# A change to a kernel

A Trainium2 kernel in Tile. Each change is traced through the code before it is run; then its result is given, and at the end why.

## The inputs

From the reference program:

~~~python
D_MODEL = 2048
BATCH = 1
SEQ = 256
DEPTH = 1
FOX_HEADS = 8
FOX_HEAD_DIM = 128
FOX_WIDTH = FOX_HEADS * FOX_HEAD_DIM
NSA_HEADS = 8
NSA_KV_GROUPS = 2
NSA_HPG = NSA_HEADS // NSA_KV_GROUPS
NSA_QK_DIM = 192
NSA_V_DIM = 128
NSA_WIDTH = NSA_HEADS * NSA_V_DIM
CMP_BLOCK = 32
CMP_STRIDE = 16
CMP_HIDDEN = 256
SEL_BLOCK = 64
SEL_TOPK = 16
SEL_LOCAL = 2
FORCE_SCORE = 1.0e4
WINDOW = 512
Q_BLOCK = 128
SEL_Q_CHUNK = 32
KV_K = NSA_KV_GROUPS * NSA_QK_DIM
KV_V = NSA_KV_GROUPS * NSA_V_DIM
D_FF = -(-(8 * D_MODEL) // (3 * 256)) * 256
RMS_EPS = 1e-6
IN_SPLITS = (FOX_WIDTH, FOX_WIDTH, FOX_WIDTH, FOX_HEADS,
             NSA_HEADS * NSA_QK_DIM, KV_K, KV_V, KV_K, KV_V, KV_K, KV_V,
             3 * NSA_HEADS, D_MODEL, D_MODEL)
D_IN = sum(IN_SPLITS)
kernel_name = "hybrid_fox_nsa_gated_parallel_block"
_drawn_inputs = setup_inputs
def setup_inputs(seed: int = 0) -> dict:
    key = jax.random.key(seed)
    ks = jax.random.split(key, 24)
    f32 = jnp.float32
    L = DEPTH
    def nrm(k, shape, fan_in):
        return jax.random.normal(k, shape, f32) * fan_in ** -0.5
    def gain(k, shape):
        return 1.0 + 0.02 * jax.random.normal(k, shape, f32)
    return {
        "x": jax.random.normal(ks[0], (BATCH, SEQ, D_MODEL), f32),
        "norm_attn": gain(ks[1], (L, D_MODEL)),
        "w_in": nrm(ks[2], (L, D_MODEL, D_IN), D_MODEL),
        "fox_f_bias": 3.0 + 0.1 * jax.random.normal(ks[3], (L, FOX_HEADS), f32),
        "fox_q_gain": gain(ks[4], (L, FOX_HEAD_DIM)),
        "fox_k_gain": gain(ks[5], (L, FOX_HEAD_DIM)),
        "nsa_q_gain": gain(ks[6], (L, NSA_QK_DIM)),
        "nsa_kc_gain": gain(ks[7], (L, NSA_QK_DIM)),
        "nsa_ks_gain": gain(ks[8], (L, NSA_QK_DIM)),
        "nsa_kw_gain": gain(ks[9], (L, NSA_QK_DIM)),
        "cmp_pe_k": 0.02 * jax.random.normal(ks[10], (L, CMP_BLOCK, NSA_QK_DIM), f32),
        "cmp_w1_k": nrm(ks[11], (L, CMP_BLOCK * NSA_QK_DIM, CMP_HIDDEN), CMP_BLOCK * NSA_QK_DIM),
        "cmp_w2_k": nrm(ks[12], (L, CMP_HIDDEN, NSA_QK_DIM), CMP_HIDDEN),
        "cmp_pe_v": 0.02 * jax.random.normal(ks[13], (L, CMP_BLOCK, NSA_V_DIM), f32),
        "cmp_w1_v": nrm(ks[14], (L, CMP_BLOCK * NSA_V_DIM, CMP_HIDDEN), CMP_BLOCK * NSA_V_DIM),
        "cmp_w2_v": nrm(ks[15], (L, CMP_HIDDEN, NSA_V_DIM), CMP_HIDDEN),
        "w_up_fox": nrm(ks[16], (L, FOX_WIDTH, D_MODEL), FOX_WIDTH),
        "w_up_nsa": nrm(ks[17], (L, NSA_WIDTH, D_MODEL), NSA_WIDTH),
        "w_out": nrm(ks[18], (L, D_MODEL, D_MODEL), D_MODEL),
        "norm_ffn": gain(ks[19], (L, D_MODEL)),
        "w_ffn_gate": nrm(ks[20], (L, D_MODEL, D_FF), D_MODEL),
        "w_ffn_up": nrm(ks[21], (L, D_MODEL, D_FF), D_MODEL),
        "w_ffn_down": nrm(ks[22], (L, D_FF, D_MODEL), D_FF),
    }
def setup_inputs(seed=0):
    import zlib
    import numpy as np
    out = dict(_drawn_inputs(seed))
    spreads = {}
    factors = {'norm_attn': 6.419,
     'fox_f_bias': 4.567,
     'fox_q_gain': 8.0,
     'fox_k_gain': 8.0,
     'nsa_q_gain': 8.0,
     'nsa_kc_gain': 8.0,
     'nsa_ks_gain': 8.0,
     'nsa_kw_gain': 8.0,
     'cmp_pe_k': 8.0,
     'cmp_pe_v': 43.274,
     'norm_ffn': 4.047}
    for name, (base, spread) in spreads.items():
        noise = np.random.default_rng([zlib.crc32(name.encode()), seed]).standard_normal(out[name].shape)
        drawn = base * np.exp(spread * noise) if base else spread * noise
        out[name] = __import__('jax').numpy.asarray(drawn.astype(out[name].dtype))
    for name, factor in factors.items():
        out[name] = (out[name] * factor).astype(out[name].dtype)
    return out
~~~

## The kernel

This version passes the check below. Parts that the changes do not touch are left out, as marked.

~~~python
from contextlib import ExitStack
import concourse.bass as bass
import concourse.tile as tile
from concourse import mybir
from concourse.masks import make_identity
from concourse._compat import with_exitstack
F32 = mybir.dt.float32
F32R = mybir.dt.float32r
AF = mybir.ActivationFunctionType
ALU = mybir.AluOpType
AX = mybir.AxisListType
P = 128
D = 2048
KB = D // P
T = 256
NT = T // P
DFF = 5632
EPS = 1e-6
NEG = -1.0e30
FH, FD = 8, 128
NH, DK, DV = 8, 192, 128
NCB, STRIDE, CBLK, CHID = 15, 16, 32, 256
OFF_FQ, OFF_FK, OFF_FV, OFF_FL, OFF_NQ = 0, 1024, 2048, 3072, 3080
OFF_KC, OFF_VC, OFF_KS, OFF_VS, OFF_KW, OFF_VW = 4616, 5000, 5256, 5640, 5896, 6280
OFF_NG, OFF_GA, OFF_GB = 6536, 6560, 8608
RAW_BUFS, SPLIT_BUFS = 5, 4
LOAD_AHEAD, SPLIT_AHEAD = 8, 3
class Chunk:
    hold = False
    def __init__(self, src, nkb, n, mm, pre=None, done=None, need=None):
        self.src, self.nkb, self.n, self.mm = src, nkb, n, mm
        self.pre, self.done, self.need = pre, done, need
        self.raw = self.hi = self.lo = None
class Task:
    def __init__(self, gen):
        self.gen, self.wait, self.over = gen, 0, False
    def step(self):
        try:
            self.wait = next(self.gen) or 1
        except StopIteration:
            self.over = True
@with_exitstack
def hybrid_block(ctx: ExitStack, tc: tile.TileContext, x, norm_attn, w_in, fox_f_bias,
# ... lines 44 to 49 left out
     w_up_fox, w_up_nsa, w_out, norm_ffn, w_ffn_gate, w_ffn_up, w_ffn_down, out) = (
# ... lines 51 to 55 left out
    keep = ctx.enter_context(tc.tile_pool(name="keep", bufs=1))
    left = ctx.enter_context(ExitStack())
    ypool = ctx.enter_context(tc.tile_pool(name="ypool", bufs=4, side="right"))
    right = ctx.enter_context(ExitStack())
    mpool = right.enter_context(tc.tile_pool(name="mpool", bufs=4, side="right"))
    xpool = right.enter_context(tc.tile_pool(name="xpool", bufs=4, side="right"))
    wstack = ctx.enter_context(ExitStack())
    wpool = wstack.enter_context(tc.tile_pool(name="wpool", bufs=1, side="right"))
    const = left.enter_context(tc.tile_pool(name="const", bufs=1))
    work = left.enter_context(tc.tile_pool(name="work", bufs=1))
    dram = ctx.enter_context(tc.tile_pool(name="dram", bufs=1, space=bass.MemoryType.DRAM))
    psum = ctx.enter_context(tc.tile_pool(name="psum", bufs=1, space=bass.MemoryType.PSUM))
    ctx.enter_context(tc.manual_schedule())
    uid = [0]
    def nm(s):
        uid[0] += 1
        return f"{s}_{uid[0]}"
    def u8(pool, shape, dt=F32):
        return pool.tile(shape, dt, tag="u8", name=nm("u8"), bufs=4)
    def wk(shape, tag, bufs, dt=F32):
        pool = keep if tag in ("qs", "sm") else work
        return pool.tile(shape, dt, tag=tag, name=nm(tag), bufs=bufs)
    def bank(tag):
        tag = "acc" if tag == "acc" else "m"
        return psum.tile([P, 512], F32, tag=tag, name=nm(tag), bufs=4)
    xin = [u8(mpool, [P, D]) for _ in range(NT)]
    def load_x(c0, c1):
        for t in range(NT):
            nc.sync.dma_start(xin[t][:, c0:c1], x[t * P:(t + 1) * P, c0:c1])
    vec = work.tile([46, P], F32, tag="pt", name="vec", bufs=2)
    nc.vector.memset(vec, 0.0)
    pek = work.tile([16, 384], F32, tag="p3", name="pek", bufs=2)
    pev = work.tile([32, P], F32, tag="p3", name="pev", bufs=2)
    fbias = const.tile([P, FH], F32, name="fbias")
    def load_vectors():
        nc.sync.dma_start(vec[16:32, :], norm_ffn.rearrange("(k p) -> k p", p=P))
        row = lambda a: a.rearrange("(o p) -> o p", o=1)
        nc.sync.dma_start(vec[32:33, :], row(fox_q_gain))
        nc.sync.dma_start(vec[33:34, :], row(fox_k_gain))
        for j, g in enumerate((nsa_q_gain, nsa_kc_gain, nsa_ks_gain, nsa_kw_gain)):
            nc.sync.dma_start(vec[34 + j:35 + j, :], row(g[0:P]))
            for o in (0, DK - P):
                nc.sync.dma_start(vec[38 + j:39 + j, o:o + DK - P], row(g[P:DK]))
        nc.sync.dma_start(pek, cmp_pe_k.rearrange("(j i) d -> j (i d)", i=2))
        nc.sync.dma_start(pev, cmp_pe_v)
        nc.sync.dma_start(fbias, fox_f_bias.partition_broadcast(P))
    vna = work.tile([16, P], F32, tag="pt", name="vna", bufs=2)
    nc.scalar.dma_start(vna, norm_attn.rearrange("(k p) -> k p", p=P))
    ident = keep.tile([P, P], F32, name="ident")
# ... lines 105 to 107 left out
    def spawn(gen):
        tk = Task(gen)
        tasks.append(tk)
        return tk
    def finish(tk):
        while not tk.over:
            tk.step()
        if tk in tasks:
            tasks.remove(tk)
    def slot():
        left = 2
        for tk in list(tasks):
            if tk.over:
                continue
            tk.wait -= 1
            if tk.wait <= 0 and left:
                tk.step()
                left -= 1
        tasks[:] = [tk for tk in tasks if not tk.over]
    def load(ch):
        ch.raw = wpool.tile([P, 1024], F32, tag="raw", name=nm("raw"), bufs=RAW_BUFS)
        eng = nc.scalar if ch is stream[0] else nc.sync
        raw, c = ch.raw[:, :ch.nkb * ch.n].rearrange("p (k n) -> p k n", k=ch.nkb), 0
        for src in ch.src:
            w = src.shape[-1]
            eng.dma_start(raw[:, :, c:c + w], src.rearrange("(k p) n -> p k n", p=P))
            c += w
        if ch is stream[0]:
            warm = wk([P, 16], "sm", 11)
            nc.scalar.activation(warm[:, 0:1], ident[:, 0:1], AF.Exp)
    def split(ch):
        m = ch.nkb * ch.n
        ch.hl = wpool.tile([P, 2, 1024], F32R, tag="hl", name=nm("hl"), bufs=SPLIT_BUFS)
        hi, lo = ch.hl[:, 0], ch.hl[:, 1]
        nc.scalar.activation(hi[:, :m], ch.raw[:, :m], AF.Copy)
        nc.vector.tensor_tensor(lo[:, :m], ch.raw[:, :m], hi[:, :m].bitcast(F32), op=ALU.subtract)
        ch.hi = hi[:, :m].rearrange("p (k n) -> p k n", k=ch.nkb)
        ch.lo = lo[:, :m].rearrange("p (k n) -> p k n", k=ch.nkb)
    def gemm(src, cols, nkb, stat, done, need=None, sizes=None):
# ... lines 147 to 150 left out
        for w in sizes or [2] * (nkb // 2):
            kb0, kb1 = kb1, kb1 + w
            first, last = kb0 == 0, kb1 == nkb
            def pre(first=first):
                if first:
                    accs.extend(bank("acc") for _ in range(NT))
            def mm(ch, kb0=kb0, w=w, first=first, last=last):
                def one(t, j):
                    kb = kb0 + j
                    h, l = stat(kb, t, 0), stat(kb, t, 1)
                    o = accs[t][:, :n]
                    nc.tensor.matmul(o, h, ch.hi[:, j], start=first and j == 0, stop=False)
                    nc.tensor.matmul(o, h, ch.lo[:, j], start=False, stop=False)
                    nc.tensor.matmul(o, l, ch.hi[:, j], start=False, stop=last and j == w - 1)
                if last:
                    for t in range(NT):
                        for j in range(w):
                            one(t, j)
                else:
                    for j in range(w):
                        for t in range(NT):
                            one(t, j)
            fin = (lambda: done(accs)) if last else None
            nd = (lambda kb0=kb0: need(kb0)) if need else None
            res.append(Chunk([src[kb0 * P:kb1 * P, c:c + m] for c, m in cols], w, n, mm, pre, fin, nd))
        return res
    vecT = keep.tile([P, 46 + 48 + 32], F32, name="vecT")
    VA, VF, VQ, VK, VNA, VNB, VPK, VPV = 0, 16, 32, 33, 34, 38, 46, 94
    base = const.tile([P, 542], F32, name="base")
    maskF = const.tile([P, 384], F32, name="maskF")
    cvalid = const.tile([P, NH], F32, name="cvalid")
    tri = const.tile([P, 256], F32, name="tri")
    slope = [2.0 ** -(h + 1) for h in range(NH)]
    nhalf = keep.tile([P, 16], F32, name="nhalf")
    nc.gpsimd.memset(nhalf, -0.5)
    rx = keep.tile([P, NT], F32, name="rx")
    rh = keep.tile([P, NT], F32, name="rh")
    def constants():
        for o, n, b, st_ in ((0, P, 0, 1), (P, T, -P, 1), (384, P, 0, 1), (512, NCB, CBLK - 1, STRIDE),
                             (527, NCB, CBLK - 1 - P, STRIDE)):
            d = base[:, o:o + n]
            nc.gpsimd.iota(d, pattern=[[st_, n]], base=b, channel_multiplier=-1,
                           allow_small_or_imprecise_dtypes=True)
            nc.gpsimd.affine_select(out=d, in_=d, pattern=[[-st_, n]], compare_op=ALU.is_ge, fill=NEG,
                                    base=-b, channel_multiplier=1)
        nc.gpsimd.memset(maskF, 0.0)
        for o, t, n in ((0, 0, P), (P, 1, T)):
            d = maskF[:, o:o + n]
            nc.gpsimd.affine_select(out=d, in_=d, pattern=[[-1, n]], compare_op=ALU.is_ge, fill=NEG,
                                    base=t * P, channel_multiplier=1)
        nc.gpsimd.memset(cvalid, 1.0)
        nc.gpsimd.affine_select(out=cvalid, in_=cvalid, pattern=[[0, NH]], compare_op=ALU.is_ge, fill=0.0,
                                base=-(CBLK - 1), channel_multiplier=1)
        nc.gpsimd.memset(tri, 1.0)
        nc.gpsimd.affine_select(out=tri[:, 0:P], in_=tri[:, 0:P], pattern=[[1, P]],
                                compare_op=ALU.is_ge, fill=0.0, base=0, channel_multiplier=-1)
    def awake(n):
        tp = bank("tp")
        for _ in range(n):
            nc.tensor.matmul(tp[:, 0:P], ident, ident, start=True, stop=True)
    awake(5)
    tp = bank("tp")
    nc.tensor.transpose(tp[:, 0:16], vna, ident[:16, :16])
    nc.vector.tensor_copy(vecT[:, 0:16], tp[:, 0:16])
    awake(3)
    def vectors():
        tp = bank("tp")
        nc.tensor.transpose(tp[:, 0:46], vec[0:46, :], ident[:46, :46])
        for y in range(3):
            nc.tensor.transpose(tp[:, VPK + 16 * y:VPK + 16 * y + 16], pek[:, y * P:(y + 1) * P], ident[:16, :16])
        nc.tensor.transpose(tp[:, VPV:VPV + 32], pev, ident[:32, :32])
        nc.vector.tensor_copy(vecT[:, 16:126], tp[:, 16:126])
    def stat_of(tiles):
        return lambda kb, t, part: tiles[kb // 4][:, part, kb % 4, t * P:(t + 1) * P]
    def transpose_gain(dst, srcs, q, gcol, ks=range(4)):
        for k in ks:
            b = bank("tp")[:, :T]
            c = q * 512 + k * P
            for t in range(NT):
                nc.tensor.transpose(b[:, t * P:(t + 1) * P], srcs[t][:, c:c + P], ident)
            g = vecT[:, gcol + q * 4 + k:gcol + q * 4 + k + 1]
            nc.scalar.activation(dst[:, 0, k], b, AF.Copy, scale=g)
            nc.vector.scalar_tensor_tensor(dst[:, 1, k], b, g, dst[:, 0, k].bitcast(F32),
                                           op0=ALU.mult, op1=ALU.subtract)
    def transpose_plain(dst, srcs):
        for t in range(NT):
            b = bank("tp")
            for j in range(4):
                nc.tensor.transpose(b[:, j * P:(j + 1) * P], srcs[t][:, j * P:(j + 1) * P], ident)
            b3 = b.rearrange("p (k c) -> p k c", k=4)
            hi = dst[:, 0, :, t * P:(t + 1) * P]
            nc.scalar.activation(hi, b3, AF.Copy)
            nc.vector.tensor_tensor(dst[:, 1, :, t * P:(t + 1) * P], b3, hi.bitcast(F32), op=ALU.subtract)
            yield 1
    def rstd_from(dst, ssq, n):
        w = ssq.shape[-1]
        v = wk([P, 16], "sm", 11)
        nc.vector.tensor_scalar(v[:, :w], ssq, 1.0 / n, EPS, op0=ALU.mult, op1=ALU.add)
        nc.gpsimd.tensor_tensor(dst, v[:, :w], nhalf[:, :w], op=ALU.pow)
    def row_ssq(dst, src):
        junk = wk([P, 512], "qs", 4)
        nc.scalar.activation(junk[:, :src.shape[-1]], src, AF.Square, accum_out=dst)
# ... lines 253 to 276 left out
    def head_norm(accs, c0, nh, dk, scale):
# ... lines 278 to 290 left out
        for t in range(NT):
# ... lines 292 to 297 left out
            if dk > P:
                nc.vector.tensor_tensor(q3[:, :, dk:2 * P], src[:, :, P:dk],
                                        cf[:, sl].unsqueeze(2).to_broadcast([P, nh, dk - P]), op=ALU.mult)
            qs.append(q)
            yield 1
        yield 2
        return qs
    def fox_qk(accs, dst, h0, scale, gcol):
        qs = yield from head_norm(accs, 0, 4, FD, scale)
        for t in range(NT):
            b = bank("tp")
            for j in range(4):
                nc.tensor.transpose(b[:, j * P:(j + 1) * P], qs[t][:, j * P:(j + 1) * P], ident)
            nc.scalar.activation(dst[:, h0:h0 + 4, t * P:(t + 1) * P], b.rearrange("p (h c) -> p h c", h=4),
                                 AF.Copy, scale=vecT[:, gcol:gcol + 1])
            yield 1
    def nsa_heads_T(qs, nh):
        b = bank("tp")
        for j in range(nh):
            for o in range(2):
                c = j * 2 * P + o * P
                nc.tensor.transpose(b[:, (o * 2 + j) * P:(o * 2 + j + 1) * P], qs[:, c:c + P], ident)
        b3 = b.rearrange("p (h c) -> p h c", h=4)
        return b3[:, 0:nh], b3[:, 2:2 + nh]
    def put_q(h0, a, b, t):
        da, db = (st[k][:, h0:h0 + 2, t * P:(t + 1) * P] for k in ("nqa", "nqb"))
        g = vecT[:, VNB:VNB + 1]
        nc.scalar.activation(da, a, AF.Copy, scale=vecT[:, VNA:VNA + 1])
        nc.scalar.activation(db, b, AF.Copy, scale=g)
        nc.vector.scalar_tensor_tensor(db[64:P], b[64:P], g[64:P], db[64:P].bitcast(F32),
                                       op0=ALU.mult, op1=ALU.subtract)
    def put_k(gi, groups, c, n, a, b):
        ga_, gb_ = vecT[:, VNA + gi:VNA + gi + 1], vecT[:, VNB + gi:VNB + gi + 1]
        ah, al, bh, bl = (k[:, groups, c:c + n] for k in (kah, kal, kbh, kbl[0:64]))
        nc.scalar.activation(ah, a, AF.Copy, scale=ga_)
        nc.scalar.activation(bh, b, AF.Copy, scale=gb_)
        nc.vector.scalar_tensor_tensor(al, a, ga_, ah.bitcast(F32), op0=ALU.mult, op1=ALU.subtract)
        nc.vector.scalar_tensor_tensor(bl, b[0:64], gb_[0:64], bh[0:64].bitcast(F32),
                                       op0=ALU.mult, op1=ALU.subtract)
    def nsa_qk(accs, c0, nh, scale, store):
        qs = yield from head_norm(accs, c0, nh, DK, scale)
        for t in range(NT):
            store(t, *nsa_heads_T(qs[t], nh))
            yield 1
    def put(eng, dst, src, t):
        if eng == "a":
            nc.scalar.activation(dst, src, AF.Copy, scale=rx[:, t:t + 1])
        else:
            nc.vector.tensor_scalar(dst, src, rx[:, t:t + 1], None, op0=ALU.mult)
    kah, kal, kbh, kbl = (const.tile([P, 2, 528], F32R, name=n) for n in ("kah", "kal", "kbh", "kbl"))
    zcol = const.tile([P, 1], F32, name="zcol")
    nc.vector.memset(zcol, 0.0)
    def zeros():
        def fill(dst, p0=0):
            nc.vector.tensor_copy(dst, zcol[p0:P].to_broadcast([P - p0, dst.shape[-1]]))
# ... lines 353 to 363 left out
    KS, KW = (P, 0), (272, 272 + P)
    vsw = const.tile([P, NT, 2, 2, DV], F32, name="vsw")
    vhl = const.tile([P, 2, 2, 2, DV], F32R, name="vhl")
    def put_v(accs, c, j, g):
        for t in range(NT):
            put("v", vsw[:, t, j, g], accs[t][:, c:c + DV], t)
        nc.scalar.activation(vhl[:, 0, j, g], vsw[:, 0, j, g], AF.Copy)
        nc.vector.tensor_tensor(vhl[:, 1, j, g], vsw[:, 0, j, g], vhl[:, 0, j, g].bitcast(F32), op=ALU.subtract)
    def kv1(accs):
        tok = st["tok"] = u8(mpool, [P, NT, 1024])
        for t in range(NT):
            put("a", tok[:, t, 0:512], accs[t], t)
            g3 = accs[t][:, 0:384].rearrange("p (g d) -> p g d", g=2)
            ext = tok[:, t, 640:896].rearrange("p (g d) -> p g d", g=2)
            put("v", ext[:, :, 0:64], g3[:, :, P:DK], t)
            put("v", ext[:, :, 64:P], g3[:, :, 0:64], t)
        st["xa", 0] = spawn(build_xa_k())
    def kv2(accs):
        tok = st["tok"]
        for t in range(NT):
            put("v", tok[:, t, 512:640], accs[t][:, 0:P], t)
        spawn(nsa_qk(accs, P, 2, 1.0, lambda t, a, b: put_k(2, slice(0, 2), KS[t], P, a, b)))
        st["xa", 1] = spawn(build_xa_v())
    def kv3(accs):
        put_v(accs, 2 * DK, 0, 0)
        spawn(nsa_qk(accs, 0, 2, 1.0, lambda t, a, b: put_k(3, slice(0, 2), KW[t], P, a, b)))
    gsw = const.tile([P, NH, 6], F32, name="gsw")
# ... lines 391 to 409 left out
    def tok_transpose(y):
        tok, tT = st["tok"], st["tT"]
        b = bank("tp")
        for g in range(2):
            for t in range(NT):
                c = (g * DK, 640 + g * P, g * DK + 64, 384 + g * P)[y]
                nc.tensor.transpose(b[:, (g * 2 + t) * P:(g * 2 + t + 1) * P], tok[:, t, c:c + P], ident)
        nc.scalar.activation(tT[:, y].rearrange("p g t -> p (g t)"), b, AF.Copy)
# ... lines 418 to 463 left out
                def mm(ch, which=which, kb0=kb0):
                    xt = st["xa_t"][2] if which else st["xa_t"][kb0 // 24]
                    o = bank("O")[:60].rearrange("p (a n) -> p a n", a=2)
                    for j in range(4):
                        s = xt[:, kb0 + j if which else (kb0 + j) % 24]
                        nc.tensor.matmul(o, s, ch.hl[:, :, j * CHID:(j + 1) * CHID], start=j == 0, stop=j == 3)
                    if kb0 == 0:
                        nc.vector.tensor_copy(cacc[:, which], o[:, 0])
                    for a in range(0 if kb0 else 1, 2):
                        nc.vector.tensor_tensor(cacc[:, which], o[:, a], cacc[:, which], op=ALU.add)
# ... lines 474 to 478 left out
    vcg = const.tile([P, 2, 2, DV], F32R, name="vcg")
    pcT = [const.tile([P, 2, T], F32R, name=f"pcT{i}") for i in range(2)]
# ... lines 481 to 528 left out
    cq = const.tile([P, NT, FH], F32, name="cq")
    def fox_decay(srcs):
# ... lines 531 to 567 left out
        cd = dram.tile([FH, T], F32, name="cd")
# ... lines 569 to 580 left out
        def divide():
            nc.vector.tensor_scalar(sm[:, :n], sm[:, :n], 1e-30, None, op0=ALU.max)
            rc = wk([P, 6], "mx", 4)
            nc.vector.reciprocal(rc[:, :n], sm[:, :n])
            if coef is not None:
                nc.vector.tensor_tensor(rc[:, :n], rc[:, :n], coef, op=ALU.mult)
            for j, (s, b, o) in enumerate(parts):
                nc.vector.tensor_scalar(o, o, rc[:, j:j + 1], None, op0=ALU.mult)
        return divide
    def put_oT(dst, h, o):
        nc.scalar.activation(dst[0][:, h], o[:, :T], AF.Copy)
        nc.vector.tensor_tensor(dst[1][:, h], o[:, :T], dst[0][:, h].bitcast(F32), op=ALU.subtract)
# ... lines 593 to 627 left out
    def nsa_attention():
# ... lines 629 to 633 left out
        def q_split(h):
            finish(st["nq"][h // 2])
            q = qsp[h] = wk([P, 2, T], "qs", 4, F32R)
            nc.scalar.activation(q[:, 0], qa[:, h], AF.Copy)
            nc.vector.tensor_tensor(q[:, 1], qa[:, h], q[:, 0].bitcast(F32), op=ALU.subtract)
# ... lines 639 to 662 left out
        def transposes(h):
            ph, pl = (wk([P, 512], "pt", 2, F32R) for _ in range(2))
            p1 = wk([P, T], "qs", 4)
            pt[h] = ph, pl, p1
            b = bank("tp")
            for j, c in enumerate((512, P, 640, 256)):
                nc.tensor.transpose(b[:, j * P:(j + 1) * P], pb[h][:, c:c + P], ident)
            b2 = bank("tp")
            for j, c in enumerate((0, 384)):
                nc.tensor.transpose(b2[:, j * P:(j + 1) * P], pb[h][:, c:c + P], ident)
            for t in range(NT):
                c = 768 + 16 * t
                nc.tensor.transpose(b2[:NCB, 256 + t * P:256 + (t + 1) * P], pb[h][:, c:c + NCB], ident)
            nc.scalar.activation(ph[:, 0:512], b, AF.Copy)
            nc.vector.tensor_copy(p1, b2[:, 0:T])
            pc = pcT[h % 2]
            nc.scalar.activation(pc[:NCB, 0], b2[:NCB, T:512], AF.Copy)
            nc.vector.tensor_tensor(pl[:, 0:512], b, ph[:, 0:512].bitcast(F32), op=ALU.subtract)
            nc.vector.tensor_tensor(pc[:NCB, 1], b2[:NCB, T:512], pc[:NCB, 0].bitcast(F32), op=ALU.subtract)
# ... lines 682 to 697 left out
        for h in range(NH + 1):
# ... lines 699 to 710 left out
            if h < NH:
                yield 1
    def fox_evac(key, gcol, h0, scale):
        def done(accs):
            if key not in st:
                st[key] = u8(mpool, [P, FH, T])
            st.setdefault("qk", []).append(spawn(fox_qk(accs, st[key], h0, scale, gcol)))
        return done
    def fv_evac(c0):
        def done(accs):
            if "fv" not in st:
                st["fv"] = u8(mpool, [P, NT, 1024])
            for t in range(NT):
                put("av"[t], st["fv"][:, t, c0:c0 + 512], accs[t], t)
        return done
    def nq_evac(h0, c0):
        def done(accs):
            if "nqa" not in st:
                st["nqa"] = u8(ypool, [P, NH, T])
                st["nqb"] = u8(ypool, [P, NH, T], F32R)
            if c0:
                st["decay"] = spawn(fox_decay([accs[t][:, 0:8] for t in range(NT)]))
                st["gate"] = spawn(nsa_gates([accs[t][:, 8 + 2 * DK:32 + 2 * DK] for t in range(NT)]))
            else:
                put_v(accs, 2 * DK, *((1, 0), (0, 1), (1, 1))[h0 // 2 - 1])
            st.setdefault("nq", []).append(spawn(nsa_qk(
                accs, c0, 2, DK ** -0.5, lambda t, a, b: put_q(h0, a, b, t))))
        return done
    sx = stat_of(xT)
    def proj(c0, n, done, *more, **kw):
        return gemm(w_in, ((c0, n),) + more, KB, sx, done, **kw)
    stream = []
    first = proj(OFF_KC, 512, kv1, sizes=[1, 1] + [2] * 7), proj(OFF_KC + 512, 512, kv2)
    stream.append(first[0].pop(0))
    for pair in zip(*first):
        stream += pair
# ... lines 747 to 755 left out
    def start_fox(fv_done):
        def done(accs):
            fv_done(accs)
            for tk in st["qk"] + [st["decay"]]:
                finish(tk)
            st["fox"] = spawn(fox_attention())
        return done
# ... lines 763 to 765 left out
    for i, ch in enumerate(mid):
        while cmps and i > first + (len(mid) - 1 - first) * (20 - len(cmps)) / 20:
            stream.append(cmps.pop(0))
        stream.append(ch)
    assert not cmps
    stream += tail
    ga = []
    def ga_chunk(i):
        def done(accs):
            if i == 0:
                ga.extend(u8(mpool, [P, D]) for _ in range(NT))
            for t in range(NT):
                put("av"[t], ga[t][:, i * 512:(i + 1) * 512], accs[t], t)
        return done
    for i in range(2):
        stream += proj(OFF_GA + 512 * i, 512, ga_chunk(i))
    def up_a_evac(i):
        def done(accs):
            o = [g[:, i * 512:(i + 1) * 512] for g in ga]
            if i < 2:
                for t in range(NT):
                    nc.vector.tensor_tensor(o[t], accs[t], o[t], op=ALU.mult)
            else:
                nc.scalar.activation(o[0], accs[0], AF.Copy)
                nc.vector.tensor_copy(o[1], accs[1])
        return done
    def stat_o(key):
        return lambda kb, t, part: st[key][part][:, kb, t * P:(t + 1) * P]
    for i in (2, 3, 0, 1):
        stream += gemm(w_up_fox, ((i * 512, 512),), 8, stat_o("oTf"), up_a_evac(i))
    mT = [None] * 8
    msrc = {}
    here = [0]
    after = []
    SW = (0, 2, 4)
    gate = {}
    def slab(t, i, h):
        return ga[t][:, i * 1024 + h * 512:i * 1024 + (h + 1) * 512]
    def ga_evac(i):
        def done(c):
            c = dict(c)
            for (t, h), g in c.items():
                nc.scalar.activation(g, g, AF.Sigmoid, scale=rx[:, t:t + 1])
            def mult():
                for (t, h), g in c.items():
                    nc.vector.tensor_tensor(slab(t, i, h), slab(t, i, h), g, op=ALU.mult)
            after.append((here[0] + 2, mult))
        return done
    def gb_evac(i):
        def done(c):
            gate[i] = dict(c)
            for (t, h), g in c.items():
                nc.scalar.activation(g, g, AF.Sigmoid, scale=rx[:, t:t + 1])
        return done
    def up_b_evac(i):
        def done(c):
            def merge():
                for h in range(2):
                    for t in range(NT):
                        m = gate[i][t, h]
                        nc.vector.tensor_tensor(m, m, slab(t, i, h), op=ALU.add)
                msrc[i] = gate.pop(i)
# ... lines 828 to 832 left out
            else:
                after.append((here[0] + 2, merge))
        return done
    pools = {}
    def open2():
        finish(st["nsa"])
        left.close()
        pools[2] = left.enter_context(tc.tile_pool(name="pool2", bufs=1, reuse_waits="tile"))
    def open_mid():
        wstack.close()
        pools[1] = left.enter_context(tc.tile_pool(name="pool1", bufs=1, reuse_waits="tile"))
    def open3():
        right.close()
        pools[3] = right.enter_context(tc.tile_pool(name="pool3", bufs=1, side="right", reuse_waits="tile"))
    def p1(shape, tag, bufs, dt=F32):
        return pools[1].tile(shape, dt, tag=tag, name=nm(tag), bufs=bufs)
    def p2(shape, tag, bufs, dt=F32):
        return pools[2].tile(shape, dt, tag=tag, name=nm(tag), bufs=bufs)
    def p3(shape, tag, bufs, dt=F32):
        return pools[3].tile(shape, dt, tag=tag, name=nm(tag), bufs=bufs)
    def part512():
        return p1([P, 512], "F", 2) if 1 in pools else wk([P, 512], "qs", 4)
    hacc = dram.tile([T, D], F32, name="hacc")
    hss = keep.tile([P, NT, 4], F32, name="hss")
    SH = (0, 2, 4, 6)
    halves = {}
    def home(key, kp, sevens):
        four = len(sevens) == 4
        if four and key == 1:
            if kp in sevens:
                halves[key, kp] = u8(ypool, [P, 2, 8, P], F32R)
                return halves[key, kp][:, :, 0:7]
            if kp == 7:
                return tuple(halves[key, o][:, :, 7] for o in sevens)
        if kp in sevens:
            return u8(ypool, [P, 2, 8, P], F32R)
        if four:
            return p3([P, 2, 2, T], "hp", 4, F32R) if kp == 7 else p3([P, 2, 2, T], "x4", 3, F32R)
        if kp == 4:
            return u8(ypool, [P, 2, 2, T], F32R)
        if kp in (1, 3):
            if (key, 1) not in halves:
                halves[key, 1] = u8(ypool, [P, 2, 2, 2, T], F32R)
            return halves[key, 1][:, kp // 2]
        return p3([P, 2, 2, T], "x4", 3, F32R)
    def put_plain(dst, b, gains):
        if isinstance(dst, tuple):
            for j, d in enumerate(dst):
                nc.scalar.activation(d[:, 0], b[:, j * P:(j + 1) * P], AF.Copy)
            for j, d in enumerate(dst):
# ... lines 883 to 917 left out
    def transpose_pair(make, srcs, c, kp, sevens, gains=None, where="tp"):
        seven = kp in sevens
        b = bank(where)
        for k in range(2):
            for o, t in enumerate((1, 0) if seven and k == 0 else (0, 1)):
                nc.tensor.transpose(b[:, (2 * k + o) * P:(2 * k + o + 1) * P],
                                    srcs[t][:, c + k * P:c + (k + 1) * P], ident)
        dst = make(kp)
        (put_seven if seven else put_plain)(dst, b, gains)
        return dst
    PARTS = 4
    nraw = [0]
    class Pair:
        def __init__(self, unit, kp, seven, srcs, mm, pre=None, mid=None, done=None):
            self.unit, self.kp, self.seven, self.srcs, self.mm = unit, kp, seven, srcs, mm
            self.pre, self.mid, self.done, self.need = pre, mid, done, None
            self.parts = 2 if seven else 1
            self.hold = self.thin = False
            self.raw = self.sums = None
            self.between, self.hurry = None, False
            self.op = []
        def load(self):
            n = nraw[0] % 3
            nraw[0] += 1
            self.raw = (p2([P, 4, 512], "raw8", 2) if n < 2 else p3([P, 4, 512], "raw8", 1) if 3 in pools else
                        u8(ypool, [P, 4, 512]))
            for src, dst in zip(self.srcs, (self.raw[:, 1:3], self.raw[:, 0:4:3])):
                nc.sync.dma_start(dst, src.rearrange("(k p) n -> p k n", p=P))
        def split(self, n):
# ... lines 947 to 969 left out
            else:
                nc.scalar.activation(h, src, AF.Copy)
            self.op.append((hi, lo))
            return lambda: nc.vector.tensor_tensor(l, src, h.bitcast(F32), op=ALU.subtract)
        def free(self):
            self.raw = self.sums = None
            self.op = []
    def unit(order, sevens, srcs, act, done, hooks=None, add=None, thin=(), hurry=None):
        hooks = hooks or {}
        plain = {(0, 0): "m2", (0, 1): "m3", (1, 0): "m4", (1, 1): "c"}
        total, seen, bk = {}, {}, {}
        for kp in order:
            for k in [f"m{j}" for j in range(1, 8)] if kp in sevens else list(plain.values()) * 2:
                total[k] = total.get(k, 0) + 1
        def mac(key, h, l, hi, lo):
            if key not in bk:
                bk[key] = bank("acc" if key in ("m1", "m5", "m6", "m7") or not sevens else "tp")
            o, n = bk[key], seen.get(key, 0)
            seen[key] = n + 1
            nc.tensor.matmul(o, h, hi, start=n == 0, stop=False)
            nc.tensor.matmul(o, h, lo, start=False, stop=False)
            nc.tensor.matmul(o, l, hi, start=False, stop=n + 1 == total[key])
        def mm_seven(ch):
            a = act(ch.kp)
            o0 = a.shape[2] - 7
            later = bool(seen)
            for key in ("m1 m2 m3 m5 m7 m6 m4" if later else "m1 m5 m7 m6 m2 m4 m3").split():
                if key == "m5" and later and not ch.hurry:
                    ch.between()
                o, part, slot_ = {"m1": (0, 0, 0), "m2": (1, 0, 1), "m3": (6, 0, 2), "m4": (2, 1, 3),
                                  "m5": (4, 1, 0), "m6": (5, 1, 2), "m7": (3, 1, 1)}[key]
                hi, lo = ch.op[part]
                mac(key, a[:, 0, o0 + o], a[:, 1, o0 + o], hi[:, slot_], lo[:, slot_])
        def mm_plain(ch):
            a = act(ch.kp)
            hi, lo = ch.op[0]
            for c in range(2):
                if c and ch.mid:
                    ch.mid()
                for t in range(NT):
# ... lines 1010 to 1034 left out
        def last():
            for k in ((0, 0), (1, 0), (0, 1), (1, 1)):
                if sevens:
                    nc.vector.tensor_tensor(sb[k], bk[plain[k]], sb[k], op=ALU.add)
                else:
                    sb[k] = bk[plain[k]]
            done(sb)
            bk.clear()
        last7 = max([j for j, kp in enumerate(order) if kp in sevens], default=-1)
        for j, kp in enumerate(order):
            def fin(j=j):
                if j == last7:
                    combine()
                if j == len(order) - 1:
                    last()
            sv = kp in sevens
            pre, mid = hooks.get((j, 0)), hooks.get((j, 1))
            stream.append(Pair(unit, kp, sv, srcs(kp), mm_seven if sv else mm_plain, pre, mid, fin))
            stream[-1].thin = kp in thin
            stream[-1].hurry = j == last7 and (len(thin) < 2 if hurry is None else hurry)
        stream[-1].hold = True
    def two(w, r0, c0):
        return lambda kp: [w[r0 + kp * 2 * P:r0 + (kp + 1) * 2 * P, c:c + 512] for c in (c0, c0 + 512)]
    def add_rows(src, c0):
        def add(c):
            for t, h in ((0, 0), (1, 0), (0, 1), (1, 1)):
                nc.gpsimd.dma_start(c[t, h], src[t * P:(t + 1) * P, c0 + h * 512:c0 + (h + 1) * 512],
                                    accum_op=ALU.add)
        return add
# ... lines 1064 to 1084 left out
    def x_pair(sevens):
        return lambda kp: xs[kp] if kp in sevens else xT[kp // 2][:, :, kp % 2 * 2:kp % 2 * 2 + 2]
    def x_sevens():
        yield from x_seven(1, ypool)
        yield 1
        yield from x_seven(3, xpool)
        while here[0] < ffn:
            yield 1
        yield from x_seven(2, ypool)
    def put_m(kp, where):
        def put():
            c = msrc[kp // 4]
            mT[kp] = transpose_pair(lambda kp: home("m", kp, SW), [c[t, kp // 2 % 2] for t in range(NT)],
                                    kp % 2 * 256, kp, SW, where=where)
        return put
    SX = (0, 1, 2, 3)
    unit((4, 5, 0, 6, 1, 2, 3, 7), (0, 1, 3), two(w_in, 0, OFF_GA + 1024), x_pair((0, 1, 3)), ga_evac(1),
         thin=(6, 7))
    for i in range(2):
        unit((4, 0, 5, 1, 6, 2, 3, 7) if i else (0, 4, 1, 5, 2, 6, 3, 7), SX, two(w_in, 0, OFF_GB + i * 1024),
             x_pair(SX), gb_evac(i), thin=(5, 6, 7) if i else (4, 5, 7))
        unit(range(4), (), two(w_up_nsa, 0, i * 1024), lambda kp: st["oTn"], up_b_evac(i),
             {(0, 1): xs.clear, (1, 0): put_m(1, "tp"), (1, 1): put_m(3, "tp"), (2, 0): put_m(0, "tp"),
              (3, 0): put_m(2, "tp")} if i else {}, thin=(1, 3) if i else ())
    wo = len(stream)
    hT = [None] * 8
    hs = {}
    def put_h(kp):
        c = hs[kp // 4]
        k = kp // 2 % 2
        make = lambda kp: (p3([P, 2, 2, T], "hp", 4, F32R) if kp % 2 else p3([P, 2, 7, P], "h7", 2, F32R) if kp < 4
                           else p3([P, 2, 8, P], "h8", 2, F32R))
        gains = [vecT[:, VF + 2 * kp + o:VF + 2 * kp + o + 1] for o in range(2)]
        hT[kp] = transpose_pair(make, [c[t, k] for t in range(NT)], kp % 2 * 256, kp, SH, gains, "acc")
    def put_hs(kp, j):
        return {(j + o // 2, o % 2): lambda o=o: put_h(kp + o) for o in range(4)}
    def h_evac(i):
        def done(c):
            hs[i] = dict(c)
            for t, h in ((0, 0), (1, 0), (0, 1), (1, 1)):
                row_ssq(hss[:, t, 2 * i + h:2 * i + h + 1], c[t, h])
                nc.gpsimd.dma_start(hacc[t * P:(t + 1) * P, (2 * i + h) * 512:(2 * i + h + 1) * 512], c[t, h])
        return done
    def h_rms():
        s2 = wk([P, 16], "sm", 11)
        nc.vector.tensor_reduce(s2[:, :NT], hss, axis=AX.X, op=ALU.add)
        rstd_from(rh, s2[:, :NT], D)
    for i in range(2):
        unit(range(8) if i else (1, 3, 0, 2, 5, 6, 4, 7), SW if i else SW[:2], two(w_out, 0, i * 1024),
             lambda kp: mT[kp], h_evac(i),
             put_hs(0, 5) if i else {(1, 0): put_m(5, "acc"), (1, 1): put_m(6, "acc"), (4, 1): put_m(4, "acc"),
                                     (5, 1): put_m(7, "acc")}, add_rows(x, i * 1024))
    hid = {}
    hsrc = {}
    GROUPS = ((0, 3), (3, 7), (7, 11))
    SD = ((0, 2), (0, 2, 4, 6), (0, 2, 4, 6))
    def hid_pair(f, a, g):
        f0, f1 = GROUPS[g]
        sevens = SD[g]
        hid[f, a] = transpose_pair(lambda kp: home(g, kp, sevens), hsrc[f], a * 256, (f - f0) * 2 + a, sevens,
                                   where="acc")
    def swiglu(f, wait=2):
        def done(c):
            c = dict(c)
            for t in range(NT):
                nc.scalar.activation(c[t, 0], c[t, 0], AF.Silu, scale=rh[:, t:t + 1])
            def mult():
                for t in range(NT):
                    nc.vector.scalar_tensor_tensor(c[t, 1], c[t, 1], rh[:, t:t + 1], c[t, 0],
                                                   op0=ALU.mult, op1=ALU.mult)
            hsrc[f] = [c[t, 1] for t in range(NT)]
            after.append((here[0] + wait, mult))
        return done
    def down(g, i):
        final = g == len(GROUPS) - 1
        def store(c):
            for t, h in ((0, 0), (1, 0), (0, 1), (1, 1)):
                rows, cols = slice(t * P, (t + 1) * P), slice((2 * i + h) * 512, (2 * i + h + 1) * 512)
                if final:
                    nc.sync.dma_start(out[rows, cols], c[t, h])
                else:
                    nc.gpsimd.dma_start(hacc[rows, cols], c[t, h], accum_op=ALU.add)
        def done(c):
            if final or not i:
                store(c)
            else:
                after.append((here[0] + 3, lambda c=dict(c): store(c)))
        return done, add_rows(hacc, i * 1024) if final else None
    def transposes(f, j):
        return {j if isinstance(j, tuple) else (j, 1): lambda: [hid_pair(f, o, g_of[f]) for o in range(2)]}
    def gate_up(f, hooks):
        four = f > 0
        unit((0, 1, 2, 3, 4, 6, 5, 7) if four else range(8), SH if four else SH[:3] if f else SH[:2], lambda kp: [w[kp * 2 * P:(kp + 1) * 2 * P, f * 512:(f + 1) * 512]
                                                        for w in (w_ffn_gate, w_ffn_up)],
             lambda kp: hT[kp], swiglu(f, 2 if f < GROUPS[-1][1] - 1 else 3), hooks, thin=(1, 3, 7) if four else ())
    def down_unit(g, i, order, hooks, thin=()):
        f0, f1 = GROUPS[g]
        done, add = down(g, i)
        final = g == len(GROUPS) - 1
        unit(order, SD[g][:3] if final and not i else SD[g], two(w_ffn_down, f0 * 512, i * 1024),
             lambda kp: hid[f0 + kp // 2, kp % 2], done, hooks, add, thin, True)
    g_of = {f: g for g, (f0, f1) in enumerate(GROUPS) for f in range(f0, f1)}
    ORDER = ((range(6), range(6)), ((0, 7, 2, 1, 4, 3, 6, 5), (0, 7, 2, 1, 4, 6, 3, 5)),
             ((0, 1, 2, 4, 3, 5, 6, 7), (0, 1, 2, 4, 3, 6, 5, 7)))
    THIN = (((), ()), ((3, 5), (3, 5)), ((1,), ()))
    for g, (f0, f1) in enumerate(GROUPS):
        more = g + 1 < len(GROUPS)
        for f in range(f0 + (1 if g else 0), f1 + (1 if more else 0)):
            gate_up(f, transposes(f - 1, (7, 0)) if f > f0 + (1 if g else 0) else
                    {} if f else {(2, 0): h_rms, **put_hs(4, 3)})
        hooks = ({}, transposes(f1, 6 if g else 4)) if more else (transposes(f1 - 1, 4), {})
        for o in range(2):
            down_unit(g, o, ORDER[g][o], hooks[o], THIN[g][o])
    nload = nsplit = 0
    XCOLS = {0: (0, 256), 3: (256, 512), 5: (512, 1024), 8: (1024, 1536), 11: (1536, 2048)}
    XT = {1: (0, (2, 3)), 3: (1, range(4)), 8: (2, range(4)), 12: (3, range(4))}
    ffn = next(j for j, ch in enumerate(stream) if isinstance(ch, Pair))
    def split_ahead(i):
        return min(i + min(SPLIT_AHEAD, 2 + i // 4), ffn - 1)
    def split_next():
        nonlocal nsplit
        split(stream[nsplit])
        nsplit += 1
        if nsplit == 1:
            transpose_gain(xT[0], xin, 0, VA, (0, 1))
    def run_att(i, ch):
# ... lines 1211 to 1235 left out
    def run_ffn(i, halfway=False):
# ... lines 1237 to 1239 left out
        if i == wo:
            open3()
        while True:
            moved = False
            split_upto = parts[npart - 1][0] if npart else ffn - 1
            raw_out = pload - 1 - split_upto
            if pload < len(stream) and raw_out < 3 and (i >= ffn or pload < ffn + 2):
                stream[pload].load()
                pload += 1
                moved = True
            elif npart < len(parts):
                j, o = parts[npart]
                out_parts = sum(1 for (q, o) in parts[:npart] if q > i or (q == i and not (halfway and o == 0)))
                if j < pload and out_parts < (PARTS if i >= ffn else 2) and (i >= ffn or i + 3 >= ffn):
                    low = stream[j].split(npart)
                    if stream[i].hold and out_parts == PARTS - 1:
                        late.append(low)
                    else:
                        low()
                    npart += 1
                    moved = True
            if not moved:
                break
    for i, ch in enumerate(stream):
        here[0] = i
        if i < ffn:
            run_att(i, ch)
        if i >= ffn and ch.pre:
            ch.pre()
        if i + 8 >= ffn:
            run_ffn(i)
        if i >= ffn:
            ch.between = lambda i=i: run_ffn(i, True)
        for at_i, fn in [x for x in after if x[0] <= i]:
            fn()
        after[:] = [x for x in after if x[0] > i]
        if ch.need:
            for tk in ch.need():
                finish(tk)
        if i < ffn and ch.pre:
            ch.pre()
        ch.mm(ch)
# ... lines 1282 to 1298 left out
_INS = ["x", "norm_attn", "w_in", "fox_f_bias", "fox_q_gain", "fox_k_gain", "nsa_q_gain", "nsa_kc_gain",
        "nsa_ks_gain", "nsa_kw_gain", "cmp_pe_k", "cmp_w1_k", "cmp_w2_k", "cmp_pe_v", "cmp_w1_v",
        "cmp_w2_v", "w_up_fox", "w_up_nsa", "w_out", "norm_ffn", "w_ffn_gate", "w_ffn_up", "w_ffn_down"]
_OUTS = [((1, 256, 2048), "float32")]
def kernel(**inputs):
# ... lines 1304 to 1310 left out
    for name in _INS:
        a = _np.ascontiguousarray(inputs[name])
        arrays[f"in_{name}_dram"] = a
        args.append(nc.dram_tensor(f"in_{name}_dram", a.shape, _mybir.dt.from_np(a.dtype), kind="ExternalInput").ap())
    for i, (shape, dtype) in enumerate(_OUTS):
        dt = _mybir.dt.from_np(_np.dtype(dtype))
        args.append(nc.dram_tensor(f"out_{i}_dram", shape, dt, kind="ExternalOutput").ap())
# ... lines 1318 to 1323 left out
~~~

## The check

Each version is built for the chip and then run in the instruction-level simulator with its race detector on. The run must end, and the outputs must be finite and agree with the reference within bounds. A version can fail by a data race, a semaphore race, a deadlock, NaN or inf, wrong values, a read of memory that it has not written, or a refusal by the build. The simulator fills memory that was never written with NaN and refuses most reads of bytes that still belong to an earlier tile. Tile gives a tile its slot at its first write; tiles of one tag take their slots in the order in which the code first writes them, while other ready work may be reordered; a deadlock over slots is found when the kernel is built.

## Change 1, to the kernel above

~~~diff
--- before.py
+++ after.py
@@ -208,7 +208,7 @@
         tp = bank("tp")
         for _ in range(n):
             nc.tensor.matmul(tp[:, 0:P], ident, ident, start=True, stop=True)
-    awake(5)
+    awake(6)
     tp = bank("tp")
     nc.tensor.transpose(tp[:, 0:16], vna, ident[:16, :16])
     nc.vector.tensor_copy(vecT[:, 0:16], tp[:, 0:16])
@@ -1097,6 +1097,8 @@
             mT[kp] = transpose_pair(lambda kp: home("m", kp, SW), [c[t, kp // 2 % 2] for t in range(NT)],
                                     kp % 2 * 256, kp, SW, where=where)
         return put
+    def put_ms(*kps):
+        return lambda: [put_m(kp, "acc")() for kp in kps]
     SX = (0, 1, 2, 3)
     unit((4, 5, 0, 6, 1, 2, 3, 7), (0, 1, 3), two(w_in, 0, OFF_GA + 1024), x_pair((0, 1, 3)), ga_evac(1),
          thin=(6, 7))
@@ -1130,14 +1132,13 @@
         nc.vector.tensor_reduce(s2[:, :NT], hss, axis=AX.X, op=ALU.add)
         rstd_from(rh, s2[:, :NT], D)
     for i in range(2):
-        unit(range(8) if i else (1, 3, 0, 2, 5, 6, 4, 7), SW if i else SW[:2], two(w_out, 0, i * 1024),
-             lambda kp: mT[kp], h_evac(i),
-             put_hs(0, 5) if i else {(1, 0): put_m(5, "acc"), (1, 1): put_m(6, "acc"), (4, 1): put_m(4, "acc"),
-                                     (5, 1): put_m(7, "acc")}, add_rows(x, i * 1024))
+        unit(range(8) if i else (1, 3, 0, 5, 2, 4, 6, 7), SW, two(w_out, 0, i * 1024), lambda kp: mT[kp], h_evac(i),
+             put_hs(0, 5) if i else {(1, 0): put_ms(5, 4), (1, 1): put_ms(6, 7)}, add_rows(x, i * 1024),
+             () if i else (5, 6, 7), True)
     hid = {}
     hsrc = {}
     GROUPS = ((0, 3), (3, 7), (7, 11))
-    SD = ((0, 2), (0, 2, 4, 6), (0, 2, 4, 6))
+    SD = ((0, 2, 4), (0, 2, 4, 6), (0, 2, 4, 6))
     def hid_pair(f, a, g):
         f0, f1 = GROUPS[g]
         sevens = SD[g]
@@ -1168,7 +1169,7 @@
             if final or not i:
                 store(c)
             else:
-                after.append((here[0] + 3, lambda c=dict(c): store(c)))
+                after.append((here[0] + 5, lambda c=dict(c): store(c)))
         return done, add_rows(hacc, i * 1024) if final else None
     def transposes(f, j):
         return {j if isinstance(j, tuple) else (j, 1): lambda: [hid_pair(f, o, g_of[f]) for o in range(2)]}
@@ -1184,15 +1185,15 @@
         unit(order, SD[g][:3] if final and not i else SD[g], two(w_ffn_down, f0 * 512, i * 1024),
              lambda kp: hid[f0 + kp // 2, kp % 2], done, hooks, add, thin, True)
     g_of = {f: g for g, (f0, f1) in enumerate(GROUPS) for f in range(f0, f1)}
-    ORDER = ((range(6), range(6)), ((0, 7, 2, 1, 4, 3, 6, 5), (0, 7, 2, 1, 4, 6, 3, 5)),
+    ORDER = (((0, 1, 2, 4, 3, 5),) * 2, ((0, 7, 2, 1, 4, 3, 6, 5), (0, 7, 2, 1, 4, 6, 3, 5)),
              ((0, 1, 2, 4, 3, 5, 6, 7), (0, 1, 2, 4, 3, 6, 5, 7)))
-    THIN = (((), ()), ((3, 5), (3, 5)), ((1,), ()))
+    THIN = (((1, 3, 5),) * 2, ((3, 5), (3, 5)), ((1,), ()))
     for g, (f0, f1) in enumerate(GROUPS):
         more = g + 1 < len(GROUPS)
         for f in range(f0 + (1 if g else 0), f1 + (1 if more else 0)):
             gate_up(f, transposes(f - 1, (7, 0)) if f > f0 + (1 if g else 0) else
                     {} if f else {(2, 0): h_rms, **put_hs(4, 3)})
-        hooks = ({}, transposes(f1, 6 if g else 4)) if more else (transposes(f1 - 1, 4), {})
+        hooks = ({}, transposes(f1, 6 if g else 5)) if more else (transposes(f1 - 1, 4), {})
         for o in range(2):
             down_unit(g, o, ORDER[g][o], hooks[o], THIN[g][o])
     nload = nsplit = 0
~~~

### Trace

1. The diff, hunk by hunk.
 - `awake(6)`: one more warm-up matmul into a "tp" bank.
 - `put_ms`: new name; a lambda that runs `put_m(kp, "acc")()` for several kps.
 - `w_out` unit i = 0: order `(1, 3, 0, 5, 2, 4, 6, 7)`, sevens now `SW` = (0, 2, 4), hooks (1,0) = kps 5 and 4, (1,1) = kps 6 and 7, thin (5, 6, 7). Both units get hurry True. Touches the "acc" banks, tag "u8" of `ypool`, tag "x4" of pool3.
 - `SD[0]` = (0, 2, 4): `home` for group 0 and the seven form of `hid` kp 4.
 - `here[0] + 5`: the delayed `hacc` store.
 - `ORDER[0]`, `THIN[0]`, and `transposes(f1, 5)` for group 0.

2. `awake`: every matmul is `start=True, stop=True` into the same bank, on one engine. The Trainium skill says matmuls start and complete in program order. `ident` is already read by the five others. Closed.

3. Do the mids of the new unit run? `ch.mid` is called in `mm_plain`, when c is 1. Position 1 is kp 3, not in (0, 2, 4), so plain. The mid runs, and kps 6 and 7 are made before positions 6 and 7. Kp 5 (position 3) and kp 4 (position 5) are made before use as well. The form of `mT[4]` is fixed by `home("m", 4, SW)` as `[P, 2, 8, P]`; `mm_seven` reads it with `o0 = 8 - 7 = 1`, as unit i = 1 already does. Names and shapes agree.

4. "acc" banks at position 1. The preceding up_b unit has no sevens, so its four keys take the four "acc" banks. The new hooks take four more: 5, 4, 6, 7. Could one wait on an unread bank? `put_m(5)` needs `msrc[1]` half 0 and `put_m(6)` needs half 1 at these very positions in the old text, and 4 and 7 read the same halves. Part of `up_b_evac` is left out. This unit's m1, m5, m6, m7 come no earlier than position 2, and last7 moves to position 5. On the printed lines the bank side agrees.

5. Tag "u8" of `ypool`, four slots. Which tiles are live when `mT[4]` is first written? `home("m", kp, SW)` has three sevens, so `four` is false: kps 1 and 3 share one u8 (`halves["m", 1]`), kp 0 takes one, kp 2 one, kp 4 one. Kps 5, 6, 7 go to "x4". The first three u8 tiles are made by the hooks of up_b unit i = 1: positions (1,0), (1,1), (2,0), (3,0), that is chunks wo-3, wo-3, wo-2, wo-1. They live on into the second `w_out` unit. One slot is left over.

6. Who else takes u8 in `ypool`? `Pair.load`: `n = nraw[0] % 3`; for n = 2 and pool 3 not open it is `u8(ypool, [P, 4, 512])`. Pairs before wo: 8 + (8 + 4) + (8 + 4) = 32. So pair wo has number 32, remainder 2; wo+1 has 33, wo+2 has 34, and wo+3 has 35, remainder 2. `open3` runs in `run_ffn` at `i == wo`. Is wo+3 loaded before that?

7. `run_ffn` at i = wo-3. Up_b pairs and pair wo (kp 1) are plain, one part each. Splits go on while `out_parts < PARTS`, 4: parts of wo-3, wo-2, wo-1, wo. Then `split_upto` = wo. A load needs `pload - 1 - split_upto < 3`; with pload = wo+3 that is wo+2-wo = 2, so wo+3 is loaded here, into `ypool`. The slot of raw 32 is freed by its split at the latest in this same call. So after wo-1 the four slots hold `halves["m", 1]`, raw 35, `mT[0]`, `mT[2]`: full.

8. When is raw 35 last read? By the split of pair wo+3. At i = wo-1 the parts are wo-1, wo, wo+1 and the first of wo+2 (kp 0, a seven with two parts): 4. At i = wo they are wo, wo+1, wo+2 first, wo+2 second: 4, so the test fails and wo+3 is not split. Chunk wo is plain, and `ch.between` is called only in `mm_seven`, so no halfway call intervenes. The next chance is `run_ffn(wo+1)`, where part wo drops out.

9. The main loop at i = wo+1: `if i >= ffn and ch.pre: ch.pre()` stands before `run_ffn(i)`. So `put_ms(5, 4)` runs first. `mT[5]` goes to "x4", in pool3 which opened at wo. `mT[4]` is the fifth u8 in `ypool`: its first write in `put_seven` needs raw 35 to be released, and the split that reads raw 35 is written after it.

10. Can the split pass ahead? The kernel enters `tc.manual_schedule()`, so program order is taken as the engines' order. The split uses `nc.scalar.activation(h, src, AF.Copy)` on one branch and `nc.vector.tensor_tensor(l, src, ...)` for the low part. `put_seven` is left out, as is part of `split`; `put_seven` has to evacuate a PSUM bank, which the Trainium skill allows only to ScalarE and VectorE besides TensorE's write, and it says those two queues are strict FIFO. The low part on VectorE, or the high part on ScalarE, then stands behind a write waiting for it. That is a cycle: `mT[4]` waits for the release of raw 35, which waits for its split, which waits behind `mT[4]`. In the old text `put_m(4)` was at (4,1), chunk wo+4, by when wo+3 had been split. The lines of `parts` and the lines after `ch.mm(ch)` are left out; nothing printed splits wo+3 earlier.

11. Group 0 of the feed-forward. `home(0, kp, (0, 2, 4))`: 0, 2, 4 each u8, 1 and 3 shared, 5 in "x4"; kp 4 was a u8 before too, so four stay four. In both down units last7 is position 3 (kp 4), and `transposes(3, 5)` lands at kp 5, plain, after `combine`; its first u8 replaces a tile whose matmuls, kps 0, 1, 2, 4, 3, are already written. Fine.

12. `here[0] + 5`: the stored copy is held two chunks longer. For group 1 the reader of `hacc`, `add_rows` in the final group, comes after three 8-pair gate units, well beyond 5. How many such result tiles exist is in left-out lines.

13. Weighing: bank, shape and naming questions come out clean. The one fault is the early `mT[4]`: five u8 tiles against four slots at chunk wo+1, with the releasing split later in code. It would be met at build, as a cycle over slots, ahead of any value. The uncertainty lies in the left-out parts of `split`, `put_seven` and the loop. The forecast is a deadlock.

Verdict before the run: it deadlocks (chance of passing: 24 in 100).

### Result

The version deadlocked.

~~~text
DeadlockException: Deadlock detected!
Tile u8_1015_5815 (needed by I-5819, InstActivation from kernel.py::907) is waiting for a slot of tag 'u8' of pool 'ypool' (bufs=4); all of that tag's slots are held by u8_986_5617, u8_989_5624, u8_992_5663, u8_999_5710.
Tile raw8_1028_5883 (needed by I-5884, InstDMACopy from kernel.py::945) is waiting for a slot of tag 'raw8' of pool 'pool2' (bufs=2); all of that tag's slots are held by raw8_1005_5728, raw8_997_5678.
Tile acc_1033_5905 (needed by I-5906, InstMatmult from kernel.py::989) is waiting for a slot of tag 'acc' of pool 'psum' (bufs=4); all of that tag's slots are held by acc_1021_5847, acc_1023_5855, acc_1029_5886, acc_1032_5901.
If the tiles on a line above must be live at the same time, raise bufs= for their tag or give some of them another tag.
  line 1319, in kernel: with _tile.TileContext(nc) as tc:
~~~

## Trying a fix

Steps 7 to 10 found it. `u8_1015_5815`, written by the activation at 907, is `mT[4]`; `u8_989_5624` is likely raw 35 among the four holders. The `raw8` and `acc` lines likely follow. `put_ms(5, 4)` set it off; one cure is to let `mT[4]` follow the split of pair `wo+3`.

~~~diff
--- before.py
+++ after.py
@@ -1134,5 +1134,5 @@
     for i in range(2):
         unit(range(8) if i else (1, 3, 0, 5, 2, 4, 6, 7), SW, two(w_out, 0, i * 1024), lambda kp: mT[kp], h_evac(i),
-             put_hs(0, 5) if i else {(1, 0): put_ms(5, 4), (1, 1): put_ms(6, 7)}, add_rows(x, i * 1024),
+             put_hs(0, 5) if i else {(1, 0): put_ms(5), (1, 1): put_ms(4, 6, 7)}, add_rows(x, i * 1024),
              () if i else (5, 6, 7), True)
     hid = {}
~~~

`run_ffn(wo+1)` counts three parts, one of `wo+1` and two of `wo+2`, so it splits `wo+3`. The mid hook at (1, 1) runs after that call, so `mT[4]` finds raw 35's readers already issued, and it still precedes position 5. The "acc" total stays four banks, and later `ypool` loads go to pool3. What remains is a hidden fault in the delayed store or the thin splits, whose lines are partly left out; a pass is likelier. Chance of passing: 80 in 100.

The patched version passed the check.

The pass confirms that kp 4's write, placed after `run_ffn(wo+1)`, cures the fault; the patched version was not run on a chip. It adds no dependency, keeps change 1, and gives up only the earlier place of kp 4 within chunk `wo+1`. A hook at (2, 0) would also follow that call. The names given to the holders stay likely, and the delayed store was not tested alone.

## Why change 1 failed

The deciding rule is the check's: a tile takes its slot at its first write, so with every slot of the tag taken, that write waits for a release. The wait closes a cycle when the releasing instruction cannot run until that write has, as when it stands behind the write on the same in-order engine. Before the change, `put_m(4, "acc")` stood at (4, 1), after the split of pair `wo+3`, and that order protected the four slots.

On a chip. The build stops while the instructions are being ordered, so no program exists and nothing reaches a chip.

The trace in hindsight. Steps 6 to 9 decided it, and they hold when recounted: pair number 35, its load at `wo-3`, four outstanding parts at `wo`, and the fifth `u8` at `wo+1`. The order of the names agrees too: `raw8_997_5678` falls between the third and fourth holder, where the load of `wo+4` at `wo-2` belongs.

Step 10 rested on left-out parts of `put_seven` and `split` and on a reading of `tc.manual_schedule()`. The message settles that the waiting write is an `InstActivation`, but does not name the blocked split. The pass of the patched version, which moves only kp 4 behind that split, bears the order out.

The doubts of step 4 on `up_b_evac` and of step 12 on the delayed store were not settled by the deadlock. The patched version keeps the early hooks for kps 5, 6 and 7 and the delay of five chunks, and its pass covers both in the simulator. No second fault showed.

To carry over. When a hook that first writes a pooled tile moves to an earlier chunk, list every holder of that tag at that chunk, prefetched raw tiles included, and check that the instructions releasing a slot do not themselves wait behind the new first write, as they would if written after it on its engine under `tc.manual_schedule()`. Writing them before it keeps them ahead of it on that engine.
